# A change to a kernel

A Trainium2 kernel in raw Bass. Each change is traced through the code before it is run; then its result is given, and at the end why.

## The inputs

From the reference program:

~~~python
D_MODEL = 2048
BATCH = 1
SEQ = 512
DEPTH = 1
PLE_DIM = 256
MLA_HEADS = 8
QK_NOPE = 128
QK_ROPE = 64
V_HEAD = 128
Q_LORA = 512
KV_LORA = 256
ROPE_THETA = 10000.0
Q_BLOCK = 128
SGU_GROUPS = 8
SGU_GROUP_DIM = 128
CHUNK = 128
MLA_WIDTH = MLA_HEADS * V_HEAD
SGU_WIDTH = SGU_GROUPS * SGU_GROUP_DIM
MIX_WIDTH = MLA_WIDTH + SGU_WIDTH
OFF_CKV = Q_LORA
OFF_KR = Q_LORA + KV_LORA
OFF_U = OFF_KR + QK_ROPE
OFF_V = OFF_U + SGU_WIDTH
IN_COLS = OFF_V + SGU_WIDTH
PEER_HEADS = 8
PEER_KEYS = 128
PEER_QDIM = 256
PEER_TOPK = 16
N_EXPERTS = PEER_KEYS * PEER_KEYS
EPS = 1e-6
kernel_name = "hymba_mla_sgu_peer_ple_block"
_drawn_inputs = setup_inputs
def setup_inputs(seed: int = 0) -> dict:
    key = jax.random.key(seed)
    ks = iter(jax.random.split(key, 40))
    def nrm(shape, scale):
        return jax.random.normal(next(ks), shape, dtype=jnp.float32) * scale
    def gain(shape):
        return 1.0 + nrm(shape, 0.02)
    L = DEPTH
    x = nrm((BATCH, SEQ, D_MODEL), 1.0)
    p = nrm((DEPTH, BATCH, SEQ, PLE_DIM), 1.0)
    positions = (jax.random.randint(next(ks), (BATCH, 1), 0, 4096, dtype=jnp.int32)
                 + jnp.arange(SEQ, dtype=jnp.int32)[None, :])
    return {
        "x": x,
        "p": p,
        "positions": positions,
        "g_mix": gain((L, D_MODEL)),
        "w_in": nrm((L, D_MODEL, IN_COLS), D_MODEL ** -0.5),
        "g_cq": gain((L, Q_LORA)),
        "w_uq": nrm((L, Q_LORA, MLA_HEADS * (QK_NOPE + QK_ROPE)), Q_LORA ** -0.5),
        "g_ckv": gain((L, KV_LORA)),
        "w_ukv": nrm((L, KV_LORA, MLA_HEADS * (QK_NOPE + V_HEAD)), KV_LORA ** -0.5),
        "g_ln_sgu": gain((L, SGU_GROUPS, SGU_GROUP_DIM)),
        "b_ln_sgu": nrm((L, SGU_GROUPS, SGU_GROUP_DIM), 0.02),
        "w_sgu": nrm((L, SGU_GROUPS, CHUNK, CHUNK), CHUNK ** -0.5),
        "b_sgu": gain((L, SGU_GROUPS, CHUNK)),
        "g_out_attn": gain((L, MLA_WIDTH)),
        "g_out_sgu": gain((L, SGU_WIDTH)),
        "w_out": nrm((L, MIX_WIDTH, D_MODEL), MIX_WIDTH ** -0.5),
        "g_ffn": gain((L, D_MODEL)),
        "w_peer_q": nrm((L, D_MODEL, PEER_HEADS * PEER_QDIM), D_MODEL ** -0.5),
        "peer_k1": nrm((L, PEER_HEADS, PEER_KEYS, PEER_QDIM // 2), (PEER_QDIM // 2) ** -0.5),
        "peer_k2": nrm((L, PEER_HEADS, PEER_KEYS, PEER_QDIM // 2), (PEER_QDIM // 2) ** -0.5),
        "peer_u": nrm((L, N_EXPERTS, D_MODEL), D_MODEL ** -0.5),
        "peer_v": nrm((L, N_EXPERTS, D_MODEL), PEER_HEADS ** -0.5),
        "g_ple": gain((L, D_MODEL)),
        "w_ple_gate": nrm((L, D_MODEL, D_MODEL), D_MODEL ** -0.5),
        "w_ple_proj": nrm((L, PLE_DIM, D_MODEL), PLE_DIM ** -0.5),
        "g_final": gain((D_MODEL,)),
    }
def setup_inputs(seed=0):
    import zlib
    import numpy as np
    out = dict(_drawn_inputs(seed))
    spreads = {}
    factors = {'g_cq': 3.633,
     'g_ckv': 2.765,
     'g_ln_sgu': 23.554,
     'b_ln_sgu': 25.01,
     'b_sgu': 16.718,
     'g_out_attn': 10.805,
     'g_out_sgu': 11.006,
     'g_ffn': 10.756,
     'g_ple': 64.0,
     'g_final': 7.494}
    for name, (base, spread) in spreads.items():
        noise = np.random.default_rng([zlib.crc32(name.encode()), seed]).standard_normal(out[name].shape)
        drawn = base * np.exp(spread * noise) if base else spread * noise
        out[name] = __import__('jax').numpy.asarray(drawn.astype(out[name].dtype))
    for name, factor in factors.items():
        out[name] = (out[name] * factor).astype(out[name].dtype)
    return out
~~~

## The kernel

This version passes the check below. Parts that the changes do not touch are left out, as marked.

~~~python
import math
import concourse.bass as bass
from concourse import mybir
from contextlib import ExitStack, contextmanager
P = 128
T = 512
NT = T // P
D = 2048
KD = D // P
HEADS = 8
ROPE_D = 64
QL, KVL = 512, 256
KQ, KKV = QL // P, KVL // P
SGU_TILES = 8
TOPK = 16
KEYS = 128
EPS = 1e-6
BT = 16
TA = T - P
TD = TA - BT
NTD = NT - 1
SETS = P // BT
PARTS = SETS // HEADS
A_PICKS = HEADS * TOPK
B_PICKS = TOPK // PARTS
PICKS = A_PICKS + B_PICKS
GROUP = 8
NGROUPS = KEYS // GROUP
BACK = [0, 1, 2, 3]
WIDE = 2048 // GROUP
HEAD_U = 4
ROUTE_U = HEAD_U * HEADS
ADDS_FIRST = 176
# ... lines 34 to 40 stand in the diff
    return (min(max(c, FIRST_PICK), LAST_PICK) - FIRST_PICK) * 2 * (U_PICKS - LATE) // (LAST_PICK - FIRST_PICK)
def v_step(g, q):
    slots = GROUP * (NGROUPS - 1) - FIRST_SLOT
    return 2 * U_PICKS + max(0, GROUP * g + q - FIRST_SLOT) * 2 * (PICKS - U_PICKS) // slots
ROW_AT, ROW_USED, ROW_TURN = [], [], []
for _j in range(PICKS):
    _at = _j % 3 if _j < U_PICKS - LATE else 2 if _j < U_PICKS else 3 + _j % 2
    ROW_USED.append(max([j for j in range(_j) if ROW_AT[j] == _at], default=-1))
# ... lines 49 to 64 left out
S0 = {}
CUM = {-2: 0, -1: 0}
_n = 0
for _name, _marks in STREAM:
    S0[_name] = _n
    for _m in _marks:
# ... lines 71 to 76 stand in the diff
    GAINS[_name] = _c
    _c += _k
NGAINS = _c
class Steps:
    def __init__(self, eng, sem):
        self.eng, self.sem, self.base, self.k = eng, sem, 0, 0
    def did(self, ins):
        ins.then_inc(self.sem, 1)
        self.k += 1
    def settle(self):
        self.eng.wait_ge(self.sem, self.base + self.k)
# ... lines 88 to 95 left out
def trunk_layer(nc, a, stream, out, gates_dram, pre_dram):
    F, R, U32, I32 = mybir.dt.float32, mybir.dt.float32r, mybir.dt.uint32, mybir.dt.int32
    ACT = mybir.ActivationFunctionType
    ALU = mybir.AluOpType
    AX = mybir.AxisListType.X
    base = (nc.sbuf_base + 31) // 32 * 32
    KB = 1024
    def at(name, shape, dt, offset):
        return nc.alloc_sbuf_tensor_at(name, [P] + shape, dt, offset=base + offset)
    H0, A0, RING0, W0, M0, C0 = 0, 32 * KB, 96 * KB, 144 * KB, 176 * KB, 192 * KB
    hT = at("hT", [KD, T], F, H0)
# ... lines 107 to 114 left out
    aL = at("aL", [KD, T], R, A0 + 32 * KB)
    qT = at("qT", [12, T], F, A0)
    kT = at("kT", [HEADS, T], F, A0 + 24 * KB)
    vA = at("vA", [NT, 1024], F, A0 + 40 * KB)
# ... lines 119 to 124 stand in the diff
    cqH = at("cqH", [KQ, T], R, W0)
    cqL = at("cqL", [KQ, T], R, W0 + 8 * KB)
    rstdL = at("rstdL", [T], F, W0)
    pqT = [at(f"pqT{i}", [2, T], F, W0 + 4 * KB * i) for i in range(2)]
    keys = at("keys", [HEADS, 2, KEYS], F, W0 + 8 * KB)
    ACT_AT = [W0, W0 + 24 * KB]
    actH = [at(f"actH{i}", [GROUP, TD], R, ACT_AT[i]) for i in range(2)]
# ... lines 132 to 141 stand in the diff
    projT = at("projT", [KD, T], F, W0 + 16 * KB)
    diag_out = at("diag_out", [NT, P], F, W0)
# ... lines 144 to 169 left out
    gates_r = at("gates_r", [NT, P], F, C0)
# ... lines 171 to 176 left out
    rstd = at("rstd", [T], F, C0 + 10 * KB)
    ident = at("ident", [P], F, C0 + 12 * KB)
    iota = at("iota", [TOPK], F, C0 + 12 * KB + 512)
    idx_b = at("idx_b", [B_PICKS], U32, C0 + 12 * KB + 576)
    gates_b = at("gates_b", [B_PICKS], F, C0 + 12 * KB + 640)
    dots_b = at("dots_b", [B_PICKS], F, C0 + 12 * KB + 704)
    pick_wb = at("pick_wb", [B_PICKS], F, C0 + 12 * KB + 768)
    sel = at("sel", [BT], F, C0 + 12 * KB + 832)
    identR = at("identR", [P], R, C0 + 13 * KB)
    causalR = at("causalR", [P], R, C0 + 13 * KB + 512)
    dots = at("dots", [P], F, C0 + 13 * KB)
    pick_w = at("pick_w", [P], F, C0 + 13 * KB + 512)
    ones = at("ones", [P], F, C0 + 14 * KB)
    gains = at("gains", [NGAINS], F, C0 + 14 * KB + 512)
# ... lines 191 to 194 left out
    idx_e = at("idx_e", [P], U32, C0 + 14 * KB + 864)
    held = at("held", [1], F, C0 + 14 * KB + 1376)
    rtok = at("rtok", [NT], F, C0 + 14 * KB + 1408)
# ... lines 198 to 200 left out
    with ctx:
        ps = ctx.enter_context(nc.psum_tensor("ps", [P, 8, 512], F))
        def sem(name):
            return ctx.enter_context(nc.semaphore(name))
        x_loaded = [sem(f"x_loaded{i}") for i in range(8)]
# ... lines 206 to 212 stand in the diff
        causal_built = sem("causal_built")
        sq_ready, sq_added, sum_done, mean_ready, root_ready, rstd_ready = (
            sem("sq_ready"), sem("sq_added"), sem("sum_done"), sem("mean_ready"), sem("root_ready"), sem("rstd_ready"))
        act_scaled, act_hi, act_lo = sem("act_scaled"), sem("act_hi"), sem("act_lo")
# ... lines 217 to 229 left out
        pre_stored = [sem(f"pre_stored{i}") for i in range(2)]
# ... lines 231 to 233 left out
        pq_copied, ps_done, tops_done, gate_sub, gate_exp, routed = (
            sem("pq_copied"), sem("ps_done"), sem("tops_done"), sem("gate_sub"), sem("gate_exp"), sem("routed"))
# ... lines 236 to 240 left out
            sem("gelu_done"), sem("act_gated"), sem("act_whi"), sem("act_wlo"), sem("h_acc"))
        gain_row_loaded, tok_done_h, tok_copied, a_tok_ready = (
# ... lines 243 to 249 stand in the diff
        sig_done, h_gated = sem("sig_done"), sem("h_gated")
        row_summed, row_mean, row_root, row_diag, row_spread = (
# ... lines 252 to 257 stand in the diff
            return gains[:, GAINS[name] + k:GAINS[name] + k + 1]
        N_SQ = {}
# ... lines 260 to 266 left out
        for name, k in (("mix", 16), ("cq", 4), ("ckv", 2), ("sgu", 8), ("attn", 8), ("ffn", 16), ("ple", 16)):
            N_SC[name] = _at
            _at += k
# ... lines 270 to 276 stand in the diff
            for i in range(8):
                sp.dma_start(hT[:, 2 * i:2 * i + 2, :], a["x"][:, 2 * i:2 * i + 2, :]).then_inc(x_loaded[i], 16)
                if i == 0:
                    sp.dma_start(raw[0][:, 1024:2048], stream["v"][0, :, 1024:2048]).then_inc(raw_loaded[0], 16)
                if i == 1:
                    sp.dma_start(raw[1][:, :], stream["v"][1, :, :]).then_inc(raw_loaded[1], 16)
# ... lines 283 to 289 left out
            def load_head(h):
                n = S0["head"] + (2 + HEAD_U) * h
                for s in range(2):
                    load(n + s, stream["pq"][2 * h + s, :, :], s)
                for s in range(HEAD_U):
                    load(n + 2 + s, stream["pu"][HEAD_U * h + s, :, :], s % 2)
# ... lines 296 to 312 stand in the diff
            def load_chunk(c, b):
                if isinstance(c, int):
                    sp.wait_ge(pre_stored[b], (c - b) * 8 + 16)
                if not (isinstance(c, int) and c < 2):
                    sp.wait_ge(act_wlo, c - 1)
                sp.dma_start(pre_in[b][:, :], pre_dram[c, :, :]).then_inc(pre_loaded[b], 16)
                sp.dma_start(gate_in[b][:, :], gates_rows[:, c, :]).then_inc(gates_loaded[b], 16)
            for c in range(KEYS - GROUP, KEYS):
                load(nu + c, stream["pu"][c, :, :], c % 2)
                if c == KEYS - GROUP:
                    for b in range(2):
# ... lines 324 to 343 stand in the diff
                for j in range(2):
                    load(S0["gate"] + 2 * i + j, stream["gate"][2 * i + j, :, :], j)
            for half in range(2):
                t = slice(256 * half, 256 * half + 256)
                for i in range(4):
                    sp.wait_ge(out_ready, 16 * half + 4 * i + 4)
                    sp.dma_start(out[:, 4 * i:4 * i + 4, t], hT[:, 4 * i:4 * i + 4, t]).then_inc(out_stored, 16)
            sp.wait_ge(out_stored, 16 * 8)
        @block.gpsimd
        def _(pool):
            for dst, src in ((ident[:, :], a["consts"][:, 0:128]), (iota[:, :], a["consts"][:, 128:128 + TOPK])):
                pool.dma_start(dst, src).then_inc(consts_loaded, 16)
# ... lines 356 to 360 left out
            nc.gpsimd.memset(rstd[:, 0:P], 0.0).then_inc(pool_step, 1)
# ... lines 362 to 375 left out
            for i in range(fills):
# ... lines 377 to 379 left out
                pool.dma_start(blank[:, 2048 * i:2048 * i + w].rearrange("p (a b) -> p a b", b=256),
                               zeros[:, :].unsqueeze(1).to_broadcast([P, w // 256, 256])).then_inc(gates_zeroed[i % 2], 16)
# ... lines 382 to 389 left out
            for i in range(4):
                pool.dma_start(hT[:, 4 * i:4 * i + 4, :], a["x"][:, 4 * i:4 * i + 4, :]).then_inc(x_again, 16)
            pool.wait_ge(act_lo, N_SC["ffn"])
# ... lines 393 to 395 left out
            def add_gates(n):
                h, r = divmod(n, NTD * TOPK)
                t, k = divmod(r, TOPK)
                if r == 0:
                    pool.wait_ge(routed, h + 1)
                    if h >= 1:
                        pool.wait_ge(gates_added[(h - 1) % 2], 16 * NTD * TOPK * ((h + 1) // 2))
                c = h * TOPK + k
                m = min(P, TD - t * P)
                pool.indirect_dma_start(
                    out=gates_flat, out_offset=bass.IndirectOffsetOnAxis(ap=idx_d[0:m, t, c:c + 1], axis=0),
                    in_=gates_r[0:m, t, c:c + 1], in_offset=None, compute_op=ALU.add).then_inc(gates_added[h % 2], 16)
            added = ADDS_FIRST
            for n in range(added):
                add_gates(n)
# ... lines 411 to 417 stand in the diff
                    pool.wait_ge(pick_done, ROW_USED[j] + 1)
                ids = idx_s[:, j:j + 1] if j < A_PICKS else idx_b[:, j - A_PICKS:j - A_PICKS + 1]
# ... lines 420 to 422 left out
            def apply_gates(c, b):
                pool.wait_ge(pre_loaded[b], (c - b) * 8 + 16)
                pool.wait_ge(gates_loaded[b], (c - b) * 8 + 16)
                nc.gpsimd.tensor_tensor(pre_in[b][:, :], pre_in[b][:, :], gate_in[b][:, :], ALU.mult).then_inc(act_gated, 1)
# ... lines 427 to 443 left out
                        if o % 2 == 1 and o // 2 + 2 < PICKS:
                            gather(o // 2 + 2)
# ... lines 446 to 456 stand in the diff
                    act.wait_ge(sq_added, n - 1)
                A(sq[k0(k) % 2][:, :], src, ACT.Square).then_inc(sq_ready, 1)
            def root(name):
                act.wait_ge(mean_ready, NORMS[name] + 1)
                dst = rstd_of(name)
                A(dst[:, :], dst[:, :], ACT.Sqrt).then_inc(root_ready, 1)
            def row_root_of(n, t):
                act.wait_ge(row_mean, n)
                A(rtok[:, t], rtok[:, t], ACT.Sqrt).then_inc(row_root, 1)
            def split_hi(name, order, dst):
                for j, k in enumerate(order):
                    act.wait_ge(act_scaled, j + 1)
                    A(dst[:, k, :], tmp[j % 2][:, :], ACT.Copy).then_inc(act_hi, 1)
            def gain_hi(name, k):
                A(aH[:, k, :], hT[:, k, :], ACT.Copy, scale=gain(name, k)).then_inc(act_hi, 1)
# ... lines 472 to 474 left out
            A(wH[0][:, 0:1024], raw[0][:, 0:1024], ACT.Copy).then_inc(first_hi, 1)
            act.wait_ge(gains_loaded, 16)
            for k in range(KD):
# ... lines 478 to 480 left out
                if k == 0:
                    act.wait_ge(raw_loaded[0], 16)
                    A(wH[0][:, 1024:2048], raw[0][:, 1024:2048], ACT.Copy).then_inc(hi_ready, 1)
# ... lines 484 to 548 left out
            for s in range(2):
                n = S0["ukv"] + s
                hi(n + 1, (n + 1) % 2, CUM[n - 1])
                for m in range(8):
                    act.wait_ge(tile_done, CUM[n - 1] + m + 1)
                    dst = kT[:, m, :] if s == 0 else vA[:, m % 4, 512 * (m // 4):512 * (m // 4) + 512]
# ... lines 555 to 614 left out
            def store_chunk(uc, b):
                act.wait_ge(gelu_done, uc + 1)
                act.dma_start(pre_dram[uc, :, :], ut[b][:, :]).then_inc(pre_stored[b], 16)
# ... lines 618 to 622 left out
            HS = 2 + HEAD_U
            def head(h, b, i, m, first=False):
                n = S0["head"] + HS * h
                at_n = lambda j: CUM[m + j] + 2 * HS * i
# ... lines 627 to 631 left out
                act.wait_ge(tile_done, at_n(0))
                A(pqT[b][:, 0, :], ps[:, 0, :], ACT.Copy).then_inc(pq_copied, 1)
# ... lines 634 to 637 left out
                act.wait_ge(tile_done, at_n(1))
                A(pqT[b][:, 1, :], ps[:, 1, :], ACT.Copy).then_inc(pq_copied, 1)
# ... lines 640 to 644 left out
            head(0, 0, 0, S0["head"], first=True)
            act.wait_ge(tok_ready, 2)
            with act.Fori(0, 3) as i:
# ... lines 648 to 653 stand in the diff
                gelu(c - 1, 1 - b)
                store_chunk(c - 1, 1 - b)
            def weight_hi(c, j, b, src):
                act.wait_ge(act_gated, c + 1)
                A(actH[b][:, j, :], src[:, :], ACT.Copy).then_inc(act_whi, 1)
            u_beat(ROUTE_U, 0, nu + ROUTE_U, 0)
            gate_exps(HEADS - 1)
            for r in range(4):
                act.wait_ge(tok_done_h, r + 1)
                A(hT[:, 4 * r:4 * r + 4, TA:T], ps[:, r, :].rearrange("p (a b) -> p a b", a=4), ACT.Copy).then_inc(tok_copied, 1)
            u_beat(ROUTE_U + 1, 1, nu + ROUTE_U + 1, 0)
            def weigh_pick(j):
# ... lines 666 to 668 left out
                else:
                    i = j - A_PICKS
                    d, w, g = dots_b[:, i:i + 1], pick_wb[:, i:i + 1], gates_b[:, i:i + 1]
                A(d, d, ACT.Gelu_apprx_tanh).then_inc(dot_gelu, 1)
                act.wait_ge(dot_gelu, j + 1)
# ... lines 674 to 681 stand in the diff
            for c in range(KEYS - GROUP, KEYS):
                u_beat(c, c % 2, nu + c, 0)
# ... lines 684 to 687 left out
            nv = S0["pv"]
            def v_beat(g, q, b, m, i, tail=False):
                hi(nv + GROUP * g + q + 1, (q + 1) % 2, CUM[m + q - 1] + 4 * GROUP * i)
# ... lines 691 to 696 stand in the diff
                            weigh_pick(o // 2)
                    weight_hi(GROUP * (g + 1) + q, q, 1 - b, pre_in[q % 2])
# ... lines 699 to 705 left out
            for q in range(GROUP):
                v_beat(g, q, 1, nv + GROUP * g, 0, tail=True)
                if q == 0:
                    for r in range(4):
                        act.wait_ge(back_done, r + 1)
                        A(hT[:, 4 * r:4 * r + 4, TA:T], ps[:, BACK[r], :].rearrange("p (a b) -> p a b", a=4),
                          ACT.Copy).then_inc(back_copied, 1)
                    act.wait_ge(back_copied, 4)
                if q == 5:
                    act.wait_ge(p_loaded, 16)
                    A(pH[:, :, :], pRaw[:, :, :], ACT.Copy).then_inc(p_hi, 1)
# ... lines 717 to 725 left out
            for s in range(2):
# ... lines 727 to 729 left out
                hi(n + 1, (n + 1) % 2, CUM[n - 1])
                for m in range(8):
# ... lines 732 to 738 stand in the diff
                A(tmp[j][:, :], tmp[j][:, :], ACT.Sigmoid).then_inc(sig_done, 1)
                act.wait_ge(h_gated, 2 * i + j + 1)
                act.wait_ge(sq_added, N_SQ["final"] - 1 + 2 * i + j)
                A(sq[j][:, :], hT[:, 2 * i + j, :], ACT.Square).then_inc(sq_ready, 1)
# ... lines 743 to 749 left out
            for half in range(2):
                t = slice(256 * half, 256 * half + 256)
                for j in range(2):
                    n = 14 + 2 * half + j
                    act.wait_ge(g_scaled, n + 1)
                    A(tmp[j][:, t], tmp[j][:, t], ACT.Sigmoid).then_inc(sig_done, 1)
                    act.wait_ge(h_gated, n + 1)
                    act.wait_ge(sq_added, N_SQ["final"] - 1 + n)
                    A(sq[j][:, t], hT[:, 14 + j, t], ACT.Square).then_inc(sq_ready, 1)
                row_root_of(2 + half, slice(2 * half, 2 * half + 2))
        @block.vector
        def _(dve):
            V = nc.vector
            st = Steps(dve, dve_step)
            def hold():
# ... lines 765 to 771 stand in the diff
                s = sq[k % 2 if par is None else par]
                if first:
                    if not (isinstance(n, int) and n == 0):
                        dve.wait_ge(sum_done, NORMS[name])
                    V.tensor_copy(ssum[:, :], s[:, :]).then_inc(sq_added, 1)
                else:
                    dve.wait_ge(sq_added, n)
                    V.tensor_tensor(ssum[:, :], ssum[:, :], s[:, :], ALU.add).then_inc(sq_added, 1)
            def mean_of(name, width, bank):
                dst = rstd_of(name)
                dve.wait_ge(sum_done, NORMS[name] + 1)
                V.tensor_scalar(dst[:, :], ps[:, bank, :], 1.0 / width, EPS, ALU.mult, ALU.add).then_inc(mean_ready, 1)
            def row_mean_of(n, width, bank, t):
                dve.wait_ge(row_summed, n)
                V.tensor_scalar(rtok[:, t], ps[:, bank, t], 1.0 / width, EPS, ALU.mult, ALU.add).then_inc(row_mean, 1)
            def row_inverse(n, t, diag=diag):
# ... lines 788 to 791 left out
                V.tensor_tensor(diag[:, t, :], ident[:, :].unsqueeze(1).to_broadcast([P, count, P]),
                                rtok[:, t].unsqueeze(2).to_broadcast([P, count, P]), ALU.mult).then_inc(row_diag, 1)
            def inverse_root(name, width, bank):
                mean_of(name, width, bank)
                dst = rstd_of(name)
                dve.wait_ge(root_ready, NORMS[name] + 1)
                V.reciprocal(dst[:, :], dst[:, :]).then_inc(rstd_ready, 1)
                dve.wait_ge(rstd_ready, NORMS[name] + 1)
            def scale_split(name, tiles, hi_dst, lo_dst):
                def low(j):
                    dve.wait_ge(act_hi, N_SC[name] + j + 1)
                    k = tiles[j][0]
                    V.tensor_tensor(lo_dst[:, k, :], tmp[j % 2][:, :], hi_dst[:, k, :].bitcast(F), ALU.subtract).then_inc(act_lo, 1)
# ... lines 805 to 866 left out
            def angle(dst, quarter):
# ... lines 868 to 873 left out
                src = tmp[0]
                for part in two_pi_parts():
                    st.did(V.scalar_tensor_tensor(dst[:, :], tmp[1][:, :], -part, src[:, :], ALU.mult, ALU.add))
                    st.settle()
                    src = dst
# ... lines 879 to 1094 left out
            def route_head(h):
# ... lines 1096 to 1108 left out
                V.tensor_tensor(gates_r[:, :, bass.ts(h, TOPK)], gate_e[:, :, :],
                                gate_inv[:, :].unsqueeze(2).to_broadcast([P, NT, TOPK]), ALU.mult).then_inc(routed, 1)
                dve.wait_ge(routed, h + 1)
            def scale_chunk(uc, b, tiles):
                dve.wait_ge(tile_done, tiles)
# ... lines 1114 to 1119 stand in the diff
                uc = HEAD_U * h
                at_n = lambda j: CUM[m + j] + 2 * HS * i
                if not first:
# ... lines 1123 to 1146 left out
                scale_chunk(uc + 2, 0, at_n(4))
                pair_more(h)
                lo(n + 6, 0)
# ... lines 1150 to 1155 stand in the diff
            nu, nv = S0["pu"] - ROUTE_U, S0["pv"]
            scale_chunk(ROUTE_U - 1, 1, CUM[nu + ROUTE_U - 1])
            lo(nu + ROUTE_U + 1, 1)
            index_of(0)
            scale_chunk(ROUTE_U, 0, CUM[nu + ROUTE_U])
            lo(nu + ROUTE_U + 2, 0)
# ... lines 1162 to 1179 stand in the diff
                dve.wait_ge(pick_weighed, j + 1)
                if j >= 1:
                    dve.wait_ge(pick_done, j)
                v3 = rows[ROW_AT[j]][:, 1, :].rearrange("p (a b) -> p a b", a=KD)
                if j < A_PICKS:
# ... lines 1185 to 1203 stand in the diff
                else:
                    add_row(o // 2)
            def weight_lo(c, j, b, src):
                dve.wait_ge(act_whi, c + 1)
                V.tensor_tensor(actL[b][:, j, :], src[:, :], actH[b][:, j, :].bitcast(F), ALU.subtract).then_inc(act_wlo, 1)
            def accumulate(k, tiles):
                dve.wait_ge(tile_done, tiles)
                h = hT[:, k, 0:TD]
                V.tensor_tensor(h, h, ps[:, 4 + k % 4, 0:TD], ALU.add).then_inc(h_acc, 1)
# ... lines 1213 to 1236 left out
            for g in range(NGROUPS - 1):
                m = nv + GROUP * g
                for q in range(GROUP):
                    if (g, q) != (0, 0):
                        v_begin(g, q, m, 0)
                    steps = range(v_step(g, q), v_step(g, q + 1))
                    for o in steps[0:1]:
                        pick_step(o)
# ... lines 1245 to 1252 stand in the diff
                add_square("ple", k, first=k == 0)
                gain_lo("ple", k)
            for q in range(GROUP):
# ... lines 1256 to 1258 left out
                if q == 6:
                    dve.wait_ge(p_hi, 1)
                    V.tensor_tensor(pL[:, :, :], pRaw[:, :, :], pH[:, :, :].bitcast(F), ALU.subtract).then_inc(p_lo, 1)
                if q == 0:
                    dve.wait_ge(h_acc, 16 * g)
                else:
                    if q == 1:
                        dve.wait_ge(b_sum_done, 1)
                        V.tensor_tensor(hT[:, :, TD:TA], hT[:, :, TD:TA],
                                        ps[:, BACK[0], 0:KD * BT].rearrange("p (k t) -> p k t", t=BT), ALU.add).then_inc(b_added, 1)
# ... lines 1269 to 1284 left out
                dve.wait_ge(tile_done, CUM[S0["gate"] + j] + 2 * i)
# ... lines 1286 to 1302 left out
                dve.wait_ge(tile_done, CUM[S0["gate"] + 13] + 2 * half + j + 1)
# ... lines 1304 to 1346 left out
        def _(pe):
# ... lines 1348 to 1524 left out
            for i, j in order:
# ... lines 1526 to 1530 left out
                if i == KD - 1:
                    ins.then_inc(tile_done, 1)
# ... lines 1533 to 1544 left out
            def scores(h, b, s):
                pe.wait_ge(pq_copied, 2 * h + s + 1)
                if s == 0:
# ... lines 1548 to 1551 left out
                    else:
                        pe.wait_ge(tops_done, h - 1)
# ... lines 1554 to 1556 left out
                ins.then_inc(ps_done, 1)
            def u_slot(n, parity, uc, j, first=False):
                if not first:
# ... lines 1560 to 1566 stand in the diff
                        pe.wait_ge(h_mixed, 15 + s)
                    else:
                        pe.wait_ge(pq_copied, 2 * h + s - 1)
                    tile(n + s, s, s, waits=N_SC["ffn"] if first and s == 0 else None)
                    if first:
                        norm_sum("ffn", 4) if s == 0 else token_rms(NORMS["ffn"] + 1, 5)
                scores(h, b, 0)
# ... lines 1574 to 1590 stand in the diff
            with pe.Fori(0, (KEYS - ROUTE_U) // 2) as i:
                for b in range(2):
                    c = ROUTE_U + 2 * i + b
                    u_slot(nu + c, b, c, b)
            def v_slot(n, parity, g, q, b, first=False):
                pe.wait_ge(lo_ready, n + 1)
                for m in range(2):
# ... lines 1598 to 1604 stand in the diff
                    else:
                        pe.wait_ge(h_acc, 16 * g + k - 3)
                    for c in range(GROUP):
# ... lines 1608 to 1612 left out
                    ins.then_inc(tile_done, 1)
            nv = S0["pv"]
            for q in range(GROUP):
                v_slot(nv + q, q % 2, 0, q, 0, first=True)
            for i in range((NGROUPS - 2) // 2):
# ... lines 1618 to 1628 stand in the diff
                ins = nc.tensor.transpose(ps[:, BACK[k // 4], (k % 4) * P:(k % 4 + 1) * P], hT[:, k, TA:T], ident[:, :])
                if k % 4 == 3:
                    ins.then_inc(back_done, 1)
            for q in range(GROUP):
                v_slot(nv + GROUP * (NGROUPS - 1) + q, q % 2, NGROUPS - 1, q, 1)
                if q == 0:
                    pe.wait_ge(back_copied, 1)
                    pe.wait_ge(sel_ready, 1)
# ... lines 1637 to 1640 left out
            for s in range(2):
                n = S0["proj"] + s
                pe.wait_ge(lo_ready, n + 1)
                for m in range(8):
                    if s == 0 and m < 4:
                        pe.wait_ge(h_acc, 16 * NGROUPS - 3 + m)
# ... lines 1647 to 1651 left out
                    ins.then_inc(tile_done, 1)
# ... lines 1653 to 1656 left out
            tile(S0["gate"], 0, 0)
            tile(S0["gate"] + 1, 1, 1)
# ... lines 1659 to 1661 left out
                    tile(S0["gate"] + 2 * i + j, j, j)
# ... lines 1663 to 1680 left out
def kernel(**inputs):
# ... lines 1682 to 1734 left out
    aps = {k: nc.dram_tensor(k, x.shape, mybir.dt.from_np(x.dtype), kind="ExternalInput").ap() for k, x in arrays.items()}
    stream = {k[2:]: x for k, x in aps.items() if k.startswith("s_")}
# ... lines 1737 to 1742 left out
~~~

## The check

Each version is built for the chip and then run in the instruction-level simulator with its race detector on. The run must end, and the outputs must be finite and agree with the reference within bounds. A version can fail by a data race, a semaphore race, a deadlock, NaN or inf, wrong values, a read of memory that it has not written, or a refusal by the build. The simulator fills memory that was never written with NaN and refuses most reads of bytes that still belong to an earlier tile.

## Change 1, to the kernel above

~~~diff
--- before.py
+++ after.py
@@ -34,7 +34,6 @@
 FIRST_PICK, LAST_PICK = ROUTE_U + 4, KEYS - GROUP - 2
 U_PICKS, LATE = 64, 4
 FIRST_SLOT = 2
-B_PREP = 1
 def u_step(c):
     if c > KEYS - GROUP:
         return 2 * (U_PICKS - LATE + min((c - KEYS + GROUP + 1) // 2, LATE))
@@ -71,6 +70,15 @@
         CUM[_n] = CUM[_n - 1] + _m
         _n += 1
 NSLOTS = _n
+def raw_at(n):
+    v = n - S0["pv"]
+    return (v - 2) % 4 if 4 <= v < KEYS - GROUP else n % 2
+RAW_PREV, RAW_LANDED = [], []
+for _n in range(NSLOTS):
+    _same = [j for j in range(_n) if raw_at(j) == raw_at(_n)]
+    RAW_PREV.append(_same[-1] if _same else -1)
+    RAW_LANDED.append(16 * (1 + len(_same)))
+RAW_LATE = RAW_LANDED[S0["proj"]] - (8 * S0["proj"] + 16)
 GAINS = {}
 _c = 0
 for _name, _k in (("mix", KD), ("ffn", KD), ("ple", KD), ("final", KD), ("attn", 8), ("sgu", 8), ("cq", KQ), ("ckv", KKV)):
@@ -119,6 +127,7 @@
     ckvH = at("ckvH", [KKV, T], R, A0 + 56 * KB)
     ckvL = at("ckvL", [KKV, T], R, A0 + 60 * KB)
     raw = [at(f"raw{i}", [2048], F, RING0 + 8 * KB * i) for i in range(2)]
+    raw += [at(f"raw{2 + i}", [2048], F, A0 + (32 + 8 * i) * KB) for i in range(2)]
     wH = [at(f"wH{i}", [2048], R, RING0 + (16 + 8 * i) * KB) for i in range(2)]
     wL = [at(f"wL{i}", [2048], R, RING0 + (32 + 8 * i) * KB) for i in range(2)]
     mixT = at("mixT", [KD, T], F, W0)
@@ -132,10 +141,10 @@
     actL = [at(f"actL{i}", [GROUP, TD], R, ACT_AT[i] + 12 * KB) for i in range(2)]
     rows = [at(f"rows{i}", [2, D], F, o) for i, o in enumerate((W0, W0 + 16 * KB, W0 + 32 * KB, A0, A0 + 16 * KB))]
     gain_row = at("gain_row", [D], F, W0 + 24 * KB)
-    a_tok = at("a_tok", [KD, T], F, A0 + 32 * KB)
-    b_rep = a_tok[:, :, 0:P]
-    b_small = a_tok[:, :, P:P + BT]
-    b_acc = a_tok[:, :, 2 * P:3 * P]
+    b_rep = at("b_rep", [KD, P], F, W0 + 16 * KB)
+    b_early = at("b_early", [KD, T], F, A0)
+    b_acc = at("b_acc", [KD, P], F, A0 + 48 * KB)
+    b_tok = at("b_tok", [KD, P], F, A0 + 56 * KB)
     pRaw = at("pRaw", [2, T], F, W0)
     pH = at("pH", [2, T], R, W0 + 4 * KB)
     pL = at("pL", [2, T], R, W0 + 8 * KB)
@@ -206,7 +215,7 @@
         first_loaded, first_hi, first_lo = sem("first_loaded"), sem("first_hi"), sem("first_lo")
         gains_loaded, consts_loaded = sem("gains_loaded"), sem("consts_loaded")
         rows_loaded, perm_loaded = sem("rows_loaded"), sem("perm_loaded")
-        raw_loaded = [sem(f"raw_loaded{i}") for i in range(2)]
+        raw_loaded = [sem(f"raw_loaded{i}") for i in range(4)]
         hi_ready, lo_ready, tile_done = sem("hi_ready"), sem("lo_ready"), sem("tile_done")
         dve_step, pool_step = sem("dve_step"), sem("pool_step")
         consts_ready = sem("consts_ready")
@@ -243,7 +252,8 @@
             sem("gain_row_loaded"), sem("tok_done_h"), sem("tok_copied"), sem("a_tok_ready"))
         row_landed = [sem(f"row_landed{i}") for i in range(5)]
         dot_done, dot_gelu, pick_weighed, pick_done = sem("dot_done"), sem("dot_gelu"), sem("pick_weighed"), sem("pick_done")
-        b_loaded, rep_ready, b_tok_done = sem("b_loaded"), sem("rep_ready"), sem("b_tok_done")
+        b_loaded, rep_ready, b_tok_done, b_tok_early, b_tok_ready = (
+            sem("b_loaded"), sem("rep_ready"), sem("b_tok_done"), sem("b_tok_early"), sem("b_tok_ready"))
         sel_ready, b_sum_done, b_added = sem("sel_ready"), sem("b_sum_done"), sem("b_added")
         back_done, back_copied = sem("back_done"), sem("back_copied")
         p_loaded, p_hi, p_lo, proj_copied = sem("p_loaded"), sem("p_hi"), sem("p_lo"), sem("proj_copied")
@@ -252,6 +262,7 @@
             sem("row_summed"), sem("row_mean"), sem("row_root"), sem("row_diag"), sem("row_spread"))
         out_ready, out_stored = sem("out_ready"), sem("out_stored")
         block = ctx.enter_context(nc.Block())
+        a_tok = ps[:, 0:4, :].rearrange("p b (c d) -> p (b c) d", c=4)
         def rstd_of(name):
             return {"cq": rstdL, "ckv": rstdL, "sgu": rstdB}.get(name, rstd)
         def gain(name, k):
@@ -270,7 +281,11 @@
         @block.sync
         def _(sp):
             def load(n, src, parity):
-                sp.wait_ge(lo_ready, n - 1)
+                if isinstance(n, int):
+                    sp.wait_ge(lo_ready, RAW_PREV[n] + 1)
+                    parity = raw_at(n)
+                else:
+                    sp.wait_ge(lo_ready, n - 1)
                 sp.dma_start(raw[parity][:, :], src).then_inc(raw_loaded[parity], 16)
             sp.dma_start(raw[0][:, 0:1024], stream["v"][0, :, 0:1024]).then_inc(first_loaded, 16)
             sp.dma_start(gains[:, :], a["gains"]).then_inc(gains_loaded, 16)
@@ -296,17 +311,7 @@
             with sp.Fori(0, HEADS) as h:
                 load_head(h)
             nu = S0["pu"] - ROUTE_U
-            for c in range(ROUTE_U, ROUTE_U + 8):
-                load(nu + c, stream["pu"][c, :, :], c % 2)
-            sp.wait_ge(routed, HEADS)
-            at_b = TD - (NTD - 1) * P
-            for h in range(HEADS):
-                for r in range(PARTS):
-                    dst = slice((h * PARTS + r) * BT, (h * PARTS + r + 1) * BT)
-                    src = slice(h * TOPK + r * B_PICKS, h * TOPK + (r + 1) * B_PICKS)
-                    sp.dma_start(idx_b[dst, :], idx_e[at_b:P, src]).then_inc(b_loaded, 16)
-                    sp.dma_start(gates_b[dst, :], gates_r[at_b:P, NTD - 1, src]).then_inc(b_loaded, 16)
-            with sp.Fori(4, (KEYS - GROUP - ROUTE_U) // 2) as i:
+            with sp.Fori(0, (KEYS - GROUP - ROUTE_U) // 2) as i:
                 for b in range(2):
                     load(nu + ROUTE_U + 2 * i + b, stream["pu"][ROUTE_U + 2 * i + b, :, :], b)
             gates_rows = gates_dram.rearrange("(p c) t -> p c t", c=KEYS)
@@ -324,20 +329,30 @@
                         sp.wait_ge(gates_added[b], 16 * NTD * TOPK * HEADS // 2)
                     sp.wait_ge(b_loaded, 32 * SETS)
                 load_chunk(c - KEYS + GROUP, c % 2)
-            def load_values(g, last=False):
-                for q in range(GROUP):
-                    load(S0["pv"] + GROUP * g + q, stream["pv"][GROUP * g + q, :, :], q % 2)
-                    if not last:
-                        load_chunk(GROUP * (g + 1) + q, q % 2)
-                    elif q == 3:
-                        sp.wait_ge(tile_done, CUM[S0["pv"] + GROUP * (NGROUPS - 1) - 1])
-                        sp.dma_start(pRaw[:, :, :], a["p"]).then_inc(p_loaded, 16)
-            load_values(0)
-            for b in range(2):
-                sp.wait_ge(pre_stored[b], 8 * KEYS)
-            for g in range(1, NGROUPS - 1):
-                load_values(g)
-            load_values(NGROUPS - 1, last=True)
+            def load_value(v):
+                if v == 4:
+                    sp.wait_ge(tile_done, CUM[S0["pv"] - 1])
+                load(S0["pv"] + v, stream["pv"][v, :, :], v % 2)
+            def load_late_chunk(v):
+                if v == GROUP:
+                    for b in range(2):
+                        sp.wait_ge(pre_stored[b], 8 * KEYS)
+                load_chunk(GROUP + v, v % 2)
+            for v in range(3):
+                load_value(v)
+            load_late_chunk(0)
+            load_value(3)
+            load_late_chunk(1)
+            load_value(4)
+            load_value(5)
+            for v in range(2, KEYS - GROUP):
+                load_late_chunk(v)
+                load_value(v + 4)
+            for v in range(KEYS - 4, KEYS):
+                load_value(v)
+                if v == KEYS - 3:
+                    sp.wait_ge(tile_done, CUM[S0["pv"] + GROUP * (NGROUPS - 1) - 1])
+                    sp.dma_start(pRaw[:, :, :], a["p"]).then_inc(p_loaded, 16)
             for j in range(2):
                 load(S0["proj"] + j, stream["proj"][j, :, :], j)
             with sp.Fori(0, 8) as i:
@@ -411,7 +426,7 @@
             pool.wait_ge(a_tok_ready, 1)
             def gather(j):
                 if j == U_PICKS:
-                    pool.wait_ge(tile_done, CUM[S0["pv"] - 1])
+                    pool.wait_ge(b_tok_ready, 1)
                 if j == A_PICKS:
                     pool.wait_ge(b_loaded, 32 * SETS)
                 if ROW_USED[j] >= 0:
@@ -446,11 +461,16 @@
         @block.scalar
         def _(act):
             A = nc.scalar.activation
-            def hi(n, parity, used):
-                act.wait_ge(raw_loaded[parity], (n - parity) * 8 + 16)
+            def hi(n, parity, used, late=0):
+                if isinstance(n, int):
+                    at_n = raw_at(n)
+                    act.wait_ge(raw_loaded[at_n], RAW_LANDED[n])
+                else:
+                    at_n = parity
+                    act.wait_ge(raw_loaded[at_n], (n - parity) * 8 + 16 + late)
                 if not (isinstance(used, int) and used <= 0):
                     act.wait_ge(tile_done, used)
-                A(wH[parity][:, :], raw[parity][:, :], ACT.Copy).then_inc(hi_ready, 1)
+                A(wH[parity][:, :], raw[at_n][:, :], ACT.Copy).then_inc(hi_ready, 1)
             def square(name, k, src):
                 n = N_SQ[name] + k
                 if not (isinstance(n, int) and n < 2):
@@ -648,6 +668,9 @@
                 for b in range(2):
                     head(2 * i + b + 1, 1 - b, i, S0["head"] + HS * (1 + b))
             head(7, 1, 3, S0["head"] + HS)
+            for r in range(4):
+                act.wait_ge(b_tok_done, r + 1)
+                A(b_early[:, 4 * r:4 * r + 4, TA:T], ps[:, r, :].rearrange("p (a b) -> p a b", a=4), ACT.Copy).then_inc(b_tok_early, 1)
             nu = S0["pu"] - ROUTE_U
             def u_beat(c, b, m, i):
                 hi(nu + c + 1, 1 - b, CUM[m - 1] + 2 * i)
@@ -674,8 +697,19 @@
                 if j == A_PICKS:
                     act.wait_ge(b_loaded, 32 * SETS)
                 A(w, d, ACT.Copy, scale=g).then_inc(pick_weighed, 1)
+            at_b = TD - (NTD - 1) * P
+            def bring_set(i):
+                h, r = divmod(i, PARTS)
+                dst = slice(i * BT, (i + 1) * BT)
+                src = slice(h * TOPK + r * B_PICKS, h * TOPK + (r + 1) * B_PICKS)
+                act.dma_start(idx_b[dst, :], idx_e[at_b:P, src]).then_inc(b_loaded, 16)
+                act.dma_start(gates_b[dst, :], gates_r[at_b:P, NTD - 1, src]).then_inc(b_loaded, 16)
             for c in range(ROUTE_U + 2, KEYS - GROUP):
                 u_beat(c, c % 2, nu + c, 0)
+                if c == ROUTE_U + 6:
+                    act.wait_ge(routed, HEADS)
+                if 0 <= c - ROUTE_U - 6 < SETS:
+                    bring_set(c - ROUTE_U - 6)
                 for o in range(u_step(c), u_step(c + 1)):
                     if o % 2 == 0:
                         weigh_pick(o // 2)
@@ -691,6 +725,8 @@
                 if isinstance(g, int) and (g, q) == (0, 0):
                     gelu(KEYS - 1, 1)
                     store_chunk(KEYS - 1, 1)
+                    act.wait_ge(b_tok_early, 4)
+                    A(b_tok[:, :, :], b_early[:, :, TA:T], ACT.Copy).then_inc(b_tok_ready, 1)
                 if not tail:
                     for o in range(v_step(g, q), v_step(g, q + 1)):
                         if o % 2 == 0:
@@ -732,7 +768,7 @@
                     act.wait_ge(tile_done, CUM[n - 1] + m + 1)
                     A(projT[:, 8 * s + m, :], ps[:, 4 + m % 4, :], ACT.Copy).then_inc(proj_copied, 1)
             def gate_tile(i, j):
-                hi(S0["gate"] + 2 * i + j + 1, (j + 1) % 2, CUM[S0["gate"] + j - 1] + 2 * i)
+                hi(S0["gate"] + 2 * i + j + 1, (j + 1) % 2, CUM[S0["gate"] + j - 1] + 2 * i, RAW_LATE)
                 if isinstance(i, int) and (i, j) == (6, 1):
                     hi(S0["gate"] + 15, 1, CUM[S0["gate"] + 13])
                 act.wait_ge(g_scaled, 2 * i + j + 1)
@@ -765,7 +801,8 @@
                 V.tensor_copy(held[:, :], ones[:, 0:1])
             def lo(n, parity):
                 dve.wait_ge(hi_ready, n + 1)
-                V.tensor_tensor(wL[parity][:, :], raw[parity][:, :], wH[parity][:, :].bitcast(F), ALU.subtract).then_inc(lo_ready, 1)
+                src = raw[raw_at(n) if isinstance(n, int) else parity]
+                V.tensor_tensor(wL[parity][:, :], src[:, :], wH[parity][:, :].bitcast(F), ALU.subtract).then_inc(lo_ready, 1)
             def add_square(name, k, first=False, par=None):
                 n = N_SQ[name] + k
                 dve.wait_ge(sq_ready, n + 1)
@@ -1114,6 +1151,15 @@
                 if not (isinstance(uc, int) and uc < 2):
                     dve.wait_ge(pre_stored[b], (uc - b) * 8)
                 V.tensor_tensor(ut[b][:, :], ps[:, 6 + b, 0:TD], rstd[:, 0:TD], ALU.mult).then_inc(chunk_scaled, 1)
+            def spread_tokens():
+                r4 = b_rep[:, :, :].rearrange("p k (r t) -> p k r t", t=BT)
+                st.did(V.tensor_tensor(r4, hT[:, :, TD:TA].unsqueeze(2).to_broadcast([P, KD, SETS, BT]),
+                                       gains[:, GAINS["ffn"]:GAINS["ffn"] + KD].unsqueeze(2).unsqueeze(3)
+                                       .to_broadcast([P, KD, SETS, BT]), ALU.mult))
+                V.tensor_reduce(sel[:, :], ident[:, :].rearrange("p (r t) -> p t r", t=BT), AX, ALU.add).then_inc(sel_ready, 1)
+                st.settle()
+                r3 = b_rep[:, :, :].rearrange("p k (r t) -> p (k r) t", t=BT)
+                V.tensor_tensor(r3, r3, rstd[:, TD:TA].unsqueeze(1).to_broadcast([P, KD * SETS, BT]), ALU.mult).then_inc(rep_ready, 1)
             HS = 2 + HEAD_U
             def retrieve(h, b, i, m, first=False):
                 n = S0["head"] + HS * h
@@ -1150,6 +1196,7 @@
                 pair_indices(h)
             retrieve(0, 0, 0, S0["head"], first=True)
             retrieve(1, 1, 0, S0["head"] + HS)
+            spread_tokens()
             with st.loop(HEADS // 2 - 1, 2 * HEAD_STEPS) as i:
                 for b in range(2):
                     retrieve(2 * i + 2 + b, b, i, S0["head"] + HS * (2 + b))
@@ -1162,18 +1209,17 @@
             route_head(HEADS - 1)
             dve.wait_ge(gain_row_loaded, 16)
             dve.wait_ge(tok_copied, 4)
-            V.scalar_tensor_tensor(a_tok[:, :, TA:T], hT[:, :, TA:T], rtok[:, NTD:NTD + 1],
+            V.scalar_tensor_tensor(a_tok, hT[:, :, TA:T], rtok[:, NTD:NTD + 1],
                                    gain_row[:, :].rearrange("p (a b) -> p a b", a=KD), ALU.mult, ALU.mult).then_inc(a_tok_ready, 1)
             dve.wait_ge(a_tok_ready, 1)
             def dot(j):
                 dve.wait_ge(row_landed[ROW_AT[j]], 16 * ROW_TURN[j])
                 if j == A_PICKS:
-                    dve.wait_ge(b_tok_done, 1)
+                    dve.wait_ge(b_tok_ready, 1)
                 if j < A_PICKS:
-                    act_of, d = a_tok[:, :, TA:T], dots[:, j:j + 1]
+                    act_of, d = a_tok, dots[:, j:j + 1]
                 else:
-                    act_of = ps[:, 0:4, :].rearrange("p b (c d) -> p (b c) d", c=4)
-                    d = dots_b[:, j - A_PICKS:j - A_PICKS + 1]
+                    act_of, d = b_tok[:, :, :], dots_b[:, j - A_PICKS:j - A_PICKS + 1]
                 r3 = rows[ROW_AT[j]][:, 0, :].rearrange("p (a b) -> p a b", a=KD)
                 V.scalar_tensor_tensor(r3, r3, 1.0, act_of, ALU.mult, ALU.mult, accum_out=d).then_inc(dot_done, 1)
             def add_row(j):
@@ -1185,19 +1231,10 @@
                     V.scalar_tensor_tensor(hT[:, :, TA:T], v3, pick_w[:, j:j + 1], hT[:, :, TA:T],
                                            ALU.mult, ALU.add).then_inc(pick_done, 1)
                 elif j == A_PICKS:
-                    V.tensor_scalar(b_acc, v3, pick_wb[:, 0:1], None, ALU.mult).then_inc(pick_done, 1)
+                    V.tensor_scalar(b_acc[:, :, :], v3, pick_wb[:, 0:1], None, ALU.mult).then_inc(pick_done, 1)
                 else:
-                    V.scalar_tensor_tensor(b_acc, v3, pick_wb[:, j - A_PICKS:j - A_PICKS + 1], b_acc,
+                    V.scalar_tensor_tensor(b_acc[:, :, :], v3, pick_wb[:, j - A_PICKS:j - A_PICKS + 1], b_acc[:, :, :],
                                            ALU.mult, ALU.add).then_inc(pick_done, 1)
-            def spread_tokens():
-                st.did(V.tensor_tensor(b_small, hT[:, :, TD:TA],
-                                       gains[:, GAINS["ffn"]:GAINS["ffn"] + KD].unsqueeze(2).to_broadcast([P, KD, BT]), ALU.mult))
-                V.tensor_reduce(sel[:, :], ident[:, :].rearrange("p (r t) -> p t r", t=BT), AX, ALU.add).then_inc(sel_ready, 1)
-                st.settle()
-                st.did(V.tensor_tensor(b_small, b_small, rstd[:, TD:TA].unsqueeze(1).to_broadcast([P, KD, BT]), ALU.mult))
-                st.settle()
-                V.tensor_copy(b_rep.rearrange("p k (r t) -> p k r t", t=BT),
-                              b_small.unsqueeze(2).to_broadcast([P, KD, SETS, BT])).then_inc(rep_ready, 1)
             def pick_step(o):
                 if o % 2 == 0:
                     dot(o // 2)
@@ -1245,8 +1282,6 @@
                     v_low(g, q)
                     for o in steps[1:]:
                         pick_step(o)
-                    if (g, q) == (B_PREP, 0):
-                        spread_tokens()
                     v_end(g, q, g % 2, m, 0)
             g = NGROUPS - 1
             def square_split(k):
@@ -1560,7 +1595,7 @@
                     pe.wait_ge(chunk_scaled, uc - 1)
                 tile(n, parity, 6 + j % 2, t=slice(0, TD))
             HS = 2 + HEAD_U
-            def head_slots(h, b, first=False):
+            def head_slots(h, b, first=False, last=False):
                 n = S0["head"] + HS * h
                 for s in range(2):
                     if first:
@@ -1574,17 +1609,26 @@
                 u_slot(n + 2, 0, HEAD_U * h, 0, first=first)
                 scores(h, b, 1)
                 for s in range(1, HEAD_U):
+                    if last and s == HEAD_U - 1:
+                        pe.wait_ge(rep_ready, 1)
+                        pe.wait_ge(pq_copied, 2 * HEADS)
+                        pe.wait_ge(tops_done, HEADS - 1)
+                        for k in range(KD):
+                            ins = nc.tensor.transpose(ps[:, k // 4, (k % 4) * P:(k % 4 + 1) * P], b_rep[:, k, :], ident[:, :])
+                            if k % 4 == 3:
+                                ins.then_inc(b_tok_done, 1)
                     u_slot(n + 2 + s, s % 2, HEAD_U * h + s, s, first=first and s == 1)
             head_slots(0, 0, first=True)
             head_slots(1, 1)
-            with pe.Fori(1, HEADS // 2) as i:
+            with pe.Fori(1, HEADS // 2 - 1) as i:
                 for b in range(2):
                     head_slots(2 * i + b, b)
+            head_slots(HEADS - 2, 0)
+            head_slots(HEADS - 1, 1, last=True)
             nu = S0["pu"] - ROUTE_U
-            pe.wait_ge(tops_done, HEADS - 1)
             for k in range(KD):
-                if k == 0:
-                    pe.wait_ge(pq_copied, 2 * HEADS)
+                if k % 4 == 0:
+                    pe.wait_ge(b_tok_early, k // 4 + 1)
                 ins = nc.tensor.transpose(ps[:, k // 4, (k % 4) * P:(k % 4 + 1) * P], hT[:, k, TA:T], ident[:, :])
                 if k % 4 == 3:
                     ins.then_inc(tok_done_h, 1)
@@ -1598,7 +1642,6 @@
                     k = 2 * q + m
                     if first and k < 4:
                         if k == 0:
-                            pe.wait_ge(tok_copied, 4)
                             pe.wait_ge(tops_done, HEADS)
                         if k >= 2:
                             pe.wait_ge(chunk_scaled, KEYS - 3 + k)
@@ -1618,11 +1661,6 @@
                 for b in range(2):
                     for q in range(GROUP):
                         g = 2 * i + 1 + b
-                        if (g, q) == (B_PREP + 1, 0):
-                            pe.wait_ge(rep_ready, 1)
-                            for k in range(KD):
-                                ins = nc.tensor.transpose(ps[:, k // 4, (k % 4) * P:(k % 4 + 1) * P], b_rep[:, k, :], ident[:, :])
-                            ins.then_inc(b_tok_done, 1)
                         v_slot(nv + GROUP * g + q, q % 2, g, q, 1 - b)
             pe.wait_ge(pick_done, PICKS)
             for k in range(KD):
~~~

### Trace

**Step 1. Hunks, in order.**
- `B_PREP` is removed.
- `raw_at`, `RAW_PREV`, `RAW_LANDED` and `RAW_LATE` are added: four raw slots for pv tiles 4..119.
- `raw[2]` and `raw[3]` sit at A0+32 and A0+40 KB.
- `a_tok` moves to PSUM banks 0-3. `b_rep` is at W0+16 KB, `b_early` at A0, `b_acc` at A0+48 KB, `b_tok` at A0+56 KB.
- There are four `raw_loaded` semaphores, plus new `b_tok_early` and `b_tok_ready`.
- `load`, `hi` and `lo` go by slot. SP loses the idx_b/gates_b copies; ACT gets them in `bring_set`.
- The SP value and chunk order changes. `gather(64)` waits `b_tok_ready`.
- ACT copies banks 0-3 to `b_early`, later to `b_tok`. `spread_tokens` moves after `retrieve(1)`.
- PE transposes `b_rep` in head 7, peels heads 6 and 7, and drops one `tok_copied` wait and the old b transposes.

**Step 2. Slot arithmetic.** Pv tiles 0..3 use n%2. `nu + c` is loaded with parity c%2, so S0["pv"] is even and these are slots 0,1,0,1. Tiles 4,5,6,7,8 get slots 2,3,0,1,2; 116..119 get 2,3,0,1; 120..127 alternate 0,1. Slots 2 and 3 take 29 tiles each, so slots 0 and 1 fall 29 behind: `RAW_LATE` = -464. `gate_tile` in a loop adds that to (n-parity)*8+16, right for both parities. Integer n uses `RAW_LANDED`, which before pv+4 equals the old formula (n=0 gives 16, n=2 gives 32). Wait values agree.

**Step 3. Overwriting raw.** `sp.wait_ge(lo_ready, RAW_PREV[n] + 1)`: tile 8 waits lo of 4, tile 120 waits lo of 118, tile 122 of 120. DVE's lo follows ACT's read through `hi_ready`. One DMA per slot is in flight, so the semaphore is not shared by two transfers. Closed.

**Step 4. Can SP's order deadlock?** The order is 0,1,2, chunk 8, 3, chunk 9, 4, 5, chunk 10, 6, ... Chunk 8+v is needed in beat v. Middle trip: value 64 waits lo(60), beat 59 or so; the next chunk, 69, serves beat 61. The end is tight: value 120 waits lo(118), made in beat 117, and only afterwards comes chunk 125, which beat 117 itself consumes. ACT's `v_beat` begins with `hi(... + q + 1)`, ahead of `weight_hi`. On DVE `v_low(g, q)` precedes `v_end(g, q, g % 2, m, 0)`; the latter takes the buffer index that `weight_lo` needs. The bodies are left out, but the signatures put lo first. Value 122 then chunk 127 has the same shape, and values 124..127 follow without chunks. No cycle is visible.

**Step 5. raw2/raw3, b_acc, b_tok over aL.** `aL` fills A0+32..64 KB and PE reads it until the last u tile. SP waits `tile_done, CUM[S0["pv"] - 1]` at v==4. ACT writes `b_tok` in `v_beat(0,0)`, whose first line `hi(..., CUM[m + q - 1] ...)` waits the same count. In the tail `gain_lo("ple")` rewrites aL: raw2 and raw3 last served tiles 116 and 117, whose lo is earlier on DVE. `b_acc` is last read for `b_sum_done`, which DVE awaits at q==1. The four ranges, 32-40, 40-48, 48-56 and 56-64, do not overlap.

**Step 6. b_early over aH.** It uses columns 384:512 only. Head 7's pq tiles read those columns, but ACT passes `at_n(1)` in `head(7)` first. U tiles read 0:368, so running them alongside is disjoint. Rows 3 and 4 overwrite this area from pick 64; `gather(64)` waits `b_tok_ready`, which follows ACT's read and transitively all u tiles. The new wait keeps the old one's protection.

**Step 7. Does that later wait hang Pool?** `b_tok_ready` needs ACT to finish u_beat 127, including work on chunks 0..7 that Pool gates. Pool's lines around gathers 64 and 65 are left out. The old wait already needed every u tile, hence ACT through beat 125 and the opening `hi` of beat 126, so most of those gates had to come before the gather. Only the positions of the last two gates are unseen. First use of pick 64 is at v slot 2, after the copy. This remains a residual risk.

**Step 8. b_rep.** W0+16..24 KB lies between `keys` (to W0+16) and `gain_row` (from W0+24). Left-out buffers could lie there; the printed ones do not during the heads. `rows[1]` overwrites it only after `a_tok_ready`, which follows `tok_copied`, `tok_done_h` and, earlier on PE, the b transposes. `spread_tokens` reads rstd after head 0 has set it up; its two steps on `r4` and `r3` are separated by `st.settle()`, and PE waits `rep_ready`. The operands have at most three free dimensions, and r4's values match the old product.

**Step 9. PSUM banks 0-3.** PE waits `pq_copied` 16 and `tops_done` 7 before the b transposes, the waits formerly guarding the same banks. ACT reads each bank after `b_tok_done`; PE rewrites bank r after `b_tok_early` r+1; ACT copies again after `tok_done_h`; DVE writes `a_tok` after `tok_copied` 4. From then u tiles use banks 6 and 7 and v tiles 4 to 7. Back transposes wait `pick_done` 144, so all dots are over. The PSUM page allows VectorE fp32 writes there and one PSUM tensor input per instruction; each dot has one. Was the removed `tok_copied` wait needed? v_slot writes banks 4+, so nothing of it is lost.

**Step 10. Progress through head 7.** PE stops before u slot 3 for `tops_done` 7 and `pq_copied` 16. Neither needs u tile 3: the pq copies follow tiles 0 and 1, and `scale_chunk(ROUTE_U - 1)` comes after `retrieve(7)`. ACT's wait for u tile 3 is in `u_beat(ROUTE_U)`, after `b_tok_early`. No cycle. Heads 6 and 7 now pass integers; the branch in `scores` before `pe.wait_ge(tops_done, h - 1)` is left out and cannot be judged.

**Step 11. bring_set.** c=38..45 issue 16 DMAs, 256 = 32*SETS, after `routed` 8. SP reaches its `b_loaded` wait only near c=120, so its loads do not starve ACT. ACT is an HWDGE queue; the DMA page has ACT-issued copies as ordinary ones.

**Step 12. pRaw.** It now follows tile 125, waiting `tile_done` through group 14. Group 15 uses the other act buffer, at W0+24 KB. ACT needs it at beat 125; nothing in SP's path waits on that.

**Step 13. Weighing.** No fault is shown by the printed lines. The riskiest new access is DVE holding `a_tok` in banks 0-3 beside PE, closed by `dve.wait_ge(tok_copied, 4)` and `pe.wait_ge(pick_done, PICKS)`. Should it fail, a hang at `gather(64)` or SP's late order comes first, then an unseen overlap at W0+16 KB. The forecast is a pass.

Verdict before the run: it passes the check (chance of passing: 79 in 100).

### Result

The version passed the check. It also gave the right result on a Trainium2 chip.

## Why change 1 passed

A near version failed with a data race:

~~~text
RaceCondition: Single-core race (core 0)
WRITE(aL_58) without proper synchronization with prior op WRITE(raw2_66) that updates raw_loaded2 to 496, but this WRITE only waited on raw_loaded2 >= 480. The prior op is SDMA packets on HWDGE queue of SP (qSPDynamicHW) engines 0,1,2,3,4,5,6,7,8,9,10,11,12,13,14,15 (#578 on engine 0).
Prior Instruction I-1134 :  SP DMACopy wait:S[lo_ready]>=309 out=[dt.float32@raw2_66_set:[[2048, 128], [1, 2048]]] in=[dt.float32@s_pv_set+32505856:[[2048, 128], [1, 2048]]] queue=qSPDynamicHW mode=Copy oob_is_err=True cce_op=AluOpType.bypass single_packet=False ant_dge_precooked=True  update:S[raw_loaded2]+=16
[cut]
~~~

From that version to this one:

~~~diff
--- before.py
+++ after.py
@@ -73,5 +73,5 @@
 def raw_at(n):
     v = n - S0["pv"]
-    return (v - 2) % 4 if 4 <= v < KEYS else n % 2
+    return (v - 2) % 4 if 4 <= v < KEYS - GROUP else n % 2
 RAW_PREV, RAW_LANDED = [], []
 for _n in range(NSLOTS):
~~~

A place that a one-line slip breaks is the reuse of `aL` as a landing area. `raw[2]` and `raw[3]` take A0+32 to A0+48 KB, inside `aL`, and the last value group rewrites `aL` through `gain_lo("ple", k)`. The line that keeps them apart is `return (v - 2) % 4 if 4 <= v < KEYS - GROUP else n % 2`. With it, slot 2 last receives tile 116 and slot 3 tile 117 (29 loads each, 464 on each semaphore). DVE consumes both in `lo` before the last group's tiles begin, and tiles 120 to 127 go to slots 0 and 1.

The near version has `< KEYS`. Slot 2 then gets every fourth tile from 4 to 124, which is 31 loads and so 31 * 16 = 496. The source offset 32505856 is 124 * 128 * 2048, so the named SP DMACopy I-1134 is the load of tile 124. The `aL` write had waited only for 480, the load of tile 120, so nothing ordered it after tile 124's landing. The writer is cut from the message; it is likely DVE's `gain_lo("ple", k)`. The rule comes from the message. The DMA page agrees that the completion semaphore orders such a transfer.

The trace in hindsight. The forecast was right. Step 5 decided it: it set the tail's `aL` rewrite against the last use of the two new slots and named tiles 116 and 117, both right; step 2's counts (29 tiles, -464) also recount. Step 9's "each dot has one" is false for the last 16 dots: they read `b_tok`, which lies in SBUF, and have no PSUM input, so the limit of one still holds. Step 13 ranked `a_tok` in banks 0-3 as the riskiest access, while the near version broke at step 5's place. Step 4 rested on `v_low` and `v_end` signatures, step 7 on Pool's left-out lines, step 8 on left-out buffers near W0+16 KB, and step 10 on a left-out branch in `scores`. The pass in the simulator and on the chip settles those doubts for this version.

To carry over. When extra DMA landing slots are laid over a buffer that a later phase rewrites, compute the last tile that lands in each overlaid slot and check that its consumer comes before the first rewrite.
